# A change to a kernel

A Trainium2 kernel in raw Bass. Each change is traced through the code before it is run; then its result is given, and at the end why.

## The inputs

From the reference program:

~~~python
D_MODEL = 1024
BATCH = 1
SEQ = 256
DEPTH = 2
HEAD_DIM = 64
GROUP_W = D_MODEL // 4
MIX_W = 4 * GROUP_W
DIFF_HEADS = GROUP_W // HEAD_DIM
DIFF_QK_DIM = HEAD_DIM // 2
CONV_W = GROUP_W
CONV_KERNEL = 31
GMLP_HEADS = GROUP_W // HEAD_DIM
GMLP_W = GROUP_W
CHUNK = 128
FOX_HEADS = GROUP_W // HEAD_DIM
FOX_W = GROUP_W
D_FF = ((8 * D_MODEL // 3 + 127) // 128) * 128
Q_BLOCK = 128
N_MOD = 9
EPS = 1e-6
NEG_INF = -1e30
DIFF_Q0 = 0
DIFF_K0 = DIFF_Q0 + DIFF_HEADS * 2 * DIFF_QK_DIM
DIFF_V0 = DIFF_K0 + DIFF_HEADS * 2 * DIFF_QK_DIM
CONV0 = DIFF_V0 + DIFF_HEADS * HEAD_DIM
GMLP0 = CONV0 + 2 * CONV_W
FOX_Q0 = GMLP0 + 2 * GMLP_W
FOX_K0 = FOX_Q0 + FOX_W
FOX_V0 = FOX_K0 + FOX_W
FOX_F0 = FOX_V0 + FOX_W
IN_COLS = FOX_F0 + FOX_HEADS
DIL_GROUPS = ((128, 1), (512, 4), (2048, 16))
HEADS_PER_DIL_GROUP = 4
N_HEADS_A = HEADS_PER_DIL_GROUP * len(DIL_GROUPS)
N_HEADS_B = 6
N_HEADS_C = 6
N_HEADS = N_HEADS_A + N_HEADS_B + N_HEADS_C
MIX_WIDTH = N_HEADS * HEAD_DIM
def setup_inputs(seed=0):
    out = dict(first_inputs(seed))
    for name, value in second_inputs(seed + 1).items():
        if name != "x":
            out[name + "_2"] = value
    return out
def setup_inputs(seed=0):
    import zlib
    import numpy as np
    out = dict(_drawn_inputs(seed))
    spreads = {}
    factors = {'diff_qk_g': 7.763,
     'diff_out_g': 5.028,
     'conv_b': 7.022,
     'conv_norm_g': 5.49,
     'conv_norm_b': 8.0,
     'gmlp_norm_g': 8.0,
     'gmlp_norm_b': 8.0,
     'gmlp_bs': 3.074,
     'fox_qk_g': 8.0}
    for name, (base, spread) in spreads.items():
        noise = np.random.default_rng([zlib.crc32(name.encode()), seed]).standard_normal(out[name].shape)
        drawn = base * np.exp(spread * noise) if base else spread * noise
        out[name] = jnp.asarray(drawn.astype(out[name].dtype))
    for name, factor in factors.items():
        out[name] = (out[name] * factor).astype(out[name].dtype)
    return out
~~~

## The kernel

This version passes the check below. Parts that the changes do not touch are left out, as marked.

~~~python
from contextlib import ExitStack
import math
import numpy as np
import concourse.bass as bass
from concourse import mybir
F32 = mybir.dt.float32
F32R = mybir.dt.float32r
ALU = mybir.AluOpType
ACT = mybir.ActivationFunctionType
AX = mybir.AxisListType
P = 128
D = 1024
S = 256
L = 2
# ... lines 15 to 39 left out
def constant_tables():
    at, parts = {}, []
    def put(name, a):
        at[name] = sum(p.shape[1] for p in parts)
# ... lines 44 to 51 left out
    put("fold", np.concatenate([np.zeros((P, 96)), r[:, None] % 32 == np.arange(32)[None, :], np.zeros((P, 96))], axis=1))
# ... lines 53 to 72 left out
    before = (k < q).astype(np.float32)
    before = np.concatenate([before[:P, :], before[P:, P:]], axis=1)
# ... lines 75 to 81 left out
    init = [0.8 - 0.6 * math.exp(-0.3 * l) for l in range(L)]
    put("lam_init", np.tile([[x, 1 - x] for x in init], (P, 1, 1)).reshape(P, 2 * L))
# ... lines 84 to 91 left out
class Engine:
    def __init__(self, e, own, plan, old):
        self.e, self.own, self.plan, self.old = e, own, plan, old
        self.part, self.layer, self.count = "pre", None, {}
    def layers(self, block):
        for layer in range(L):
# ... lines 98 to 100 left out
        self.layer = None
# ... lines 102 to 108 left out
    def step(self, mark=None, sem=None, by=1):
        s = sem or self.own
# ... lines 111 to 120 left out
    def at(self, mark=None):
# ... lines 122 to 129 left out
    def _chunks(self, phase, n, one, two):
        layer = self.layer or 0
        return n + (layer * one if phase in ONE else L * one + layer * two)
    def split_chunk(self, phase, i):
        return self._chunks(phase, SPLIT_START[phase] + i, SPLIT_CHUNKS["one"], SPLIT_CHUNKS["two"])
    def freed(self, phase, i, before=False):
# ... lines 136 to 166 left out
def ada_chunk(phase, step, layer):
    c = ADA_AT.get((phase, step))
    if c is None or c >= ADA_CHUNKS and layer + 1 == L:
# ... lines 170 to 174 left out
        layer, c = layer - 1, c + ADA_CHUNKS
# ... lines 176 to 189 left out
def between_heads():
    halves_ = iter([(p, half) for p in range(BEFORE_HEADS, 30) for half in range(2)])
    return [tuple(next(halves_) for _ in range(n)) for n in (3,) * 4 + (2,) * 7 + (1,) * 8]
Z2_BETWEEN = between_heads()
AFTER_F2, AFTER_DN = ("f1", "z2 0"), ("z2 1", "final")
# ... lines 195 to 228 left out
def place_heads(heads):
# ... lines 230 to 237 left out
        before = last.get((kind, i))
        last[kind, i] = frees
        return i, before
    for u, h in enumerate(heads):
        h.u, h.pair = u, u // 2
        if h.kind == "stick":
            h.sb = [take("stick banks", 4, f"copied {h.name} 0")]
            h.tp = [take("tp", SLOTS, f"sp {h.name}"), take("tp", SLOTS, f"arg {h.name}")]
# ... lines 246 to 260 left out
def build(nc, dram, out, at, old):
    plan = Plan()
    with ExitStack() as ctx:
        def sb(name, *shape, dtype=F32):
            return ctx.enter_context(nc.sbuf_tensor(name, [P, *shape], dtype))
        def sem(name):
            return ctx.enter_context(nc.semaphore(name))
# ... lines 268 to 272 left out
        hn, hn_lo = sb("hn", KT, S, dtype=F32R), sb("hn_lo", KT, S, dtype=F32R)
        square, square_sum = sb("square", 2, S), sb("square_sum", S)
        rstd = sb("rstd", S)
        n_const = dram["constants"].shape[1]
        const = sb("const", n_const)
        mod = sb("mod", MOD_TILES)
        der = sb("der", 64)
        cond = sb("cond", KT)
        norm2 = sb("norm2", 40)
        stat = sb("stat", 4, 16)
        small = sb("small", 64)
        ident_r, unseen = sb("ident_r", P, dtype=F32R), sb("unseen", P, dtype=F32R)
        arena_start = sb("arena_start", 80)
        arena = sb("arena", ARENA)
        arena_at = nc.sbuf_base - 4 * ARENA
        def rounded(name, start, *dims):
            assert start + int(np.prod(dims)) <= ARENA
            return nc.alloc_sbuf_tensor_at(name, [P, *dims], dtype=F32R, offset=arena_at + 4 * start)
        def view(start, *dims):
            n = int(np.prod(dims))
            assert start + n <= ARENA
            v = arena[:, start:start + n]
            names = " ".join(f"d{i}" for i in range(len(dims)))
            if len(dims) == 1:
                return v
            return v.rearrange(f"p ({names}) -> p {names}", **{f"d{i}": d for i, d in enumerate(dims[1:], 1)})
        act_tmp = view(ARENA - 1024, 2, 512)
        ada_acc = view(ARENA - 2048, 2, ADA_COLS)
        ada_columns = view(ARENA - 2048, sum(n for _, n in ADA_BATCHES) * 16)
        wf_hi, wf_lo = rounded("wf_hi", 0, KT, P), rounded("wf_lo", KT * P, KT, P)
        wf_parts = rounded("wf_parts", 2 * KT * P, 2, 4 * KT)
        par_at = ARENA - 2048 - L * N_PAR
        par_all = view(par_at, L, N_PAR)
        ada = view(0, 2, 8, ADA_COLS)
        first_ada = (view(0, 8, ADA_COLS), view(4096, 8, ADA_COLS), view(12288, 8, ADA_COLS), view(16384, 4, ADA_COLS),
                     ring[:, 3].rearrange("p (k a) n -> p k (a n)", a=2))
        ada_row = act_tmp[0:1]
        gated = rounded("gated", 8192, FT, 2, S)
        x_rows, x_squares = view(8192 + 2048, 2, D), view(8192 + 2048, KT, S)
        tile1, turned1 = view(0, SLOTS, SCW), view(SLOTS * SCW, SLOTS, SCW)
        o = 2 * SLOTS * SCW
        place = {}
        for name, dims in (("qd", (8, S)), ("kd", (2, S)), ("vd", (2, S)), ("qf", (4, S)), ("kf", (2, S)),
                           ("vf", (2, S)), ("mix", (8, S)), ("fa", (4, S)), ("fb", (S,)), ("yp", (2, 288)), ("cv", (2, S)),
                           ("u", (2, S)), ("vg", (2, S)), ("ft", (3, S)), ("od", (2, S)),
                           ("cg", (2, S)), ("cd", (2, S)), ("qs", (2, 2 * S)), ("rr", (2, 2 * S))):
            place[name] = view(o, *dims)
            o += int(np.prod(dims))
        assert o <= par_at, o
        qd, kd, vd, qf, kf, vf, mix, fa, fb, yp, cv, u_, vg, ft, od, cg, cd, qs, rr = place.values()
        rows = view(8192, L, P)
        rows_cw = view(8192 + 256, L, P)
        rows_ws = view(8192 + 512, L, 4, P)
        rows_n2 = view(8192 + 1536, P)
        rows_c = view(8192 + 1664, P)
        q2 = view(0, 24, S)
        k2 = view(6144, 12, S)
        v2 = view(9216, 2, MIXW2)
        gates = view(12288, 24, S)
        o2 = view(18432, KT, S)
        merged = view(9216, KT, S)
        up2 = rounded("up2", 0, 32, 2, S)
        tile2, turned2 = view(20480, SLOTS, SCW), view(20480 + SLOTS * SCW, SLOTS, SCW)
        by_cos = view(20480, 2, S)
        result, result_rows = view(16384, KT, S), view(0, 2, D)
        def tab(name, n=P, off=0):
            return const[:, at[name] + off:at[name] + off + n]
        ident, ones = tab("ident"), tab("ones")
        norm_total, norm_rstd = bank[:, 4, 0:S], bank[:, 4, S:2 * S]
        normed = bank[:, 5:7, 0:S]
        eps = tab("eps", 1)
        tensor_done, scalar_done = sem("tensor_done"), sem("scalar_done")
        vector_done, pool_done = sem("vector_done"), sem("pool_done")
        weights_used = sem("weights_used")
        silu_done, relu_done = sem("silu_done"), sem("relu_done")
        parts_done = sem("parts_done")
        weights_rounded, weights_split = sem("weights_rounded"), sem("weights_split")
        weights_free = [sem(f"weights_free_{i}") for i in range(RING)]
        weights_in = [sem(f"weights_in_{i}") for i in range(RING)]
        ada_in = [sem("ada_in_0"), sem("ada_in_1")]
        first_ada_in = [sem(f"first_ada_in_{i}") for i in range(5)]
        ada_summed, ada_reduced = sem("ada_summed"), sem("ada_reduced")
        x_in, tables_in, rows_in = sem("x_in"), sem("tables_in"), sem("rows_in")
        params_in, stored = sem("params_in"), sem("stored")
        passed = [sem("tensor_passed"), sem("vector_passed"), sem("sync_passed")]
        def done_by(mark):
            return {"turned": tensor_done, "arg": tensor_done, "out": tensor_done, "copied": scalar_done,
                    "max": vector_done, "sp": vector_done, "neg": vector_done}[mark.split()[0]]
        block = ctx.enter_context(nc.Block())
        assert L == 2
# ... lines 363 to 369 stand in the diff
            eng = Engine(sp, weights_used, plan, old)
            sp.dma_start(x_rows,
                         dram["x"][0].rearrange("(t p) d -> p t d", p=P)).then_inc(x_in, 16)
            def ada_source(layer, c, k0=0, nk=KT):
                return dram["ada_w"][layer, k0 * P:(k0 + nk) * P, c * ADA_COLS:(c + 1) * ADA_COLS] \
                    .rearrange("(k p) n -> p k n", p=P)
            def ada_fill(layer, c):
                n = ada_sums(layer, c)
                if (layer, c) == (0, ADA_FIRST + 1):
                    sp.wait_ge(tensor_done, eng.at("first ada 1"))
                else:
                    sp.wait_ge(ada_summed, n - 1)
                sp.sem_inc(passed[2], 1)
                sp.dma_start(ada[:, c % 2], ada_source(layer, c)).then_inc(ada_in[c % 2], 16)
            def load(dst, src):
                sp.dma_start(dst, src).then_inc(rows_in, 16)
                n_rows[0] += 1
            for c in range(2):
                sp.dma_start(first_ada[c], ada_source(0, c)).then_inc(first_ada_in[c], 16)
            for l in range(L):
                for r, name in ((R_ADA_B, "ada_b"), (R_CONV_B, "conv_b"), (R_CONV_G, "conv_norm_g"),
                                (R_CONV_NB, "conv_norm_b")):
                    src = dram[name][l].rearrange("(k p) -> k p", p=P)
                    load(rows[r:r + src.shape[0], l], src)
                load(rows[R_NORM_G:R_NORM_G + 24, l], dram["norm_g"][l].rearrange("a (k p) -> (a k) p", p=P))
                for r, src, n in ((R_DQ, dram["diff_qk_g"][l, 0:1], 4), (R_DK, dram["diff_qk_g"][l, 1:2], 4),
                                  (R_FQ, dram["fox_qk_g"][l, 0:1], 2), (R_FK, dram["fox_qk_g"][l, 1:2], 2),
                                  (R_DO, dram["diff_out_g"][l:l + 1], 2)):
                    w = P // n
                    load(rows[r:r + 1, l].rearrange("o (a b) -> o a b", a=n),
                         src.rearrange("o (a b) -> o a b", a=1).to_broadcast([1, n, w]))
                load(rows_cw[0:62, l], dram["conv_w"][l].rearrange("j (t p) -> (j t) p", p=P))
                load(rows_ws[:, l], dram["gmlp_ws"][l].rearrange("h t s -> t h s"))
            load(rows_n2[0:16], dram["norm_mix_2"].rearrange("l (k p) -> (l k) p", p=P))
            load(rows_n2[16:32], dram["norm_mlp_2"].rearrange("l (k p) -> (l k) p", p=P))
            load(rows_n2[32:40], dram["norm_final_2"].rearrange("(k p) -> k p", p=P))
            sp.dma_start(first_ada[2], ada_source(0, 2)).then_inc(first_ada_in[2], 16)
            def fill(phase, i, nk, *sources):
                s = slot_of(phase, i)
                sp.wait_ge(weights_free[s], eng.freed(phase, i, before=True))
                sp.sem_inc(passed[2], 1)
                k = 0
                for src in sources:
                    n = src.shape[1]
                    assert k + n <= nk
                    sp.dma_start(ring[:, s, k:k + n, :], src).then_inc(weights_in[s], 16)
                    k += n
            def chunk(w, layer, k0, nk, col):
                return w[layer, k0 * P:(k0 + nk) * P, col:col + 256].rearrange("(k p) n -> p k n", p=P)
            def param_loads():
# ... lines 420 to 427 stand in the diff
                    load(par_all[:, l, O_FB:O_FB + 4], dram["fox_fb"][l:l + 1].to_broadcast([P, 4]))
                    load(par_all[:, l, O_LAM:O_LAM + 128],
                         dram["diff_lambda"][l:l + 1].rearrange("o a b -> o (a b)").to_broadcast([P, 128]))
                    yield
                    bs = par_all[:, l, O_BS:O_BS + 256].rearrange("p (i t) -> p i t", i=2)
                    for j in range(4):
                        load(bs[64 * (j % 2):64 * (j % 2) + 64, j // 2],
                             dram["gmlp_bs"][l, j:j + 1].to_broadcast([64, P]))
                    yield
                    for k, name in ((0, "gmlp_norm_g"), (1, "gmlp_norm_b")):
                        load(par_all[:, l, O_GG + k * 256:O_GG + (k + 1) * 256],
                             dram[name][l:l + 1].to_broadcast([P, 256]))
                    yield
                    load(par_all[:, l, O_WF:O_WF + 32].rearrange("p (k h) -> p k h", k=KT),
                         dram["w_in"][l, :, FOX_F0:FOX_F0 + 4].rearrange("(k p) h -> p k h", p=P))
                    yield
            params = param_loads()
            fill("f1in", 0, 8, chunk(dram["ffn1_w_in"], 0, 0, 8, 0))
            for half in range(2):
# ... lines 447 to 454 stand in the diff
                                continue
                        if s == "f1" and layer == 0 and (p, r) == (1, 1):
                            sp.wait_ge(tensor_done, eng.at("first ada row 3"))
                        fill(s + "in", 2 * p + r, 8, chunk(w_in, layer, 0, 8, 256 * p + r * D_FF))
                    of = ada_chunk(s + "in", p, layer)
                    if of:
                        ada_fill(*of)
                for i in range(16):
# ... lines 463 to 468 stand in the diff
                ffn("f1", dram["ffn1_w_in"], dram["ffn1_w_out"], layer)
                for _, chunks, col, _ in Z_UNITS:
                    for j, i in enumerate(chunks):
                        nk = 8 // len(chunks)
                        fill("z", i, nk, chunk(dram["w_in"], layer, nk * j, nk, col))
                for i in range(4):
                    fill("o", i, 8, chunk(dram["w_out"], layer, 0, 8, 256 * i))
                ffn("f2", dram["ffn2_w_in"], dram["ffn2_w_out"], layer)
            for layer in eng.layers("two"):
                for _, chunks, col, _ in Z2_UNITS:
                    for j, i in enumerate(chunks):
                        nk = 8 // len(chunks)
                        fill("z2", i, nk, chunk(dram["w_in_2"], layer, nk * j, nk, col))
                for i in range(4):
                    fill("y", i, 8, chunk(dram["w_out_a_2"], layer, 0, 2, 256 * i),
                         chunk(dram["w_out_b_2"], layer, 0, 3, 256 * i), chunk(dram["w_out_c_2"], layer, 0, 3, 256 * i))
                for i in range(4):
                    fill("wo", i, 8, chunk(dram["w_o_2"], layer, 0, 8, 256 * i))
                for i in range(16):
                    fill("up", i, 8, chunk(dram["w_up_2"], layer, 0, 8, 256 * i))
                for i in range(16):
                    k0, nk = DN_PARTS[i % 4]
                    fill("dn", i, nk, chunk(dram["w_down_2"], layer, k0, nk, 256 * (i // 4)))
            for t in range(2):
                for j in range(2):
                    sp.wait_ge(scalar_done, eng.at(f"result {t} {j}"))
                    sp.dma_start(out[0, t * P:(t + 1) * P, 512 * j:512 * (j + 1)],
                                 result_rows[:, t, 512 * j:512 * (j + 1)]).then_inc(stored, 16)
            sp.wait_ge(stored, 64)
        @block.gpsimd
        def _(pool):
            eng = Engine(pool, pool_done, plan, old)
            def split(phase, i):
                r, q = slot_of(phase, i), split_slot(phase, i)
                for half, done in enumerate((weights_split, weights_free[r])):
                    k0, n = halves(phase, i)[half]
                    ks = slice(half * 4, half * 4 + n)
                    pool.wait_ge(weights_rounded, eng.split_chunk(phase, i) * 2 + half + 1)
                    pool.tensor_tensor(w_lo[:, q, ks], ring[:, r, k0:k0 + n], w_hi[:, q, ks], ALU.subtract) \
                        .then_inc(done, 1)
            for layer in eng.layers("one"):
                for phase in ("f1in", "f1out", "z", "f2in", "f2out"):
                    for i in range(ONE[phase]):
                        split(phase, i)
            for layer in eng.layers("two"):
                for phase in ("z2", "up", "dn"):
                    for i in range(TWO[phase]):
                        split(phase, i)
            eng._close()
        @block.tensor
        def _(pe):
            eng = Engine(pe, tensor_done, plan, old)
            mm = pe.matmul
            for slot in weights_free:
                pe.sem_inc(slot, 1)
            pe.sem_inc(weights_used, eng.step(None, weights_used, 4))
            def turn(dst, src, mark=None):
                n = src.shape[0]
                i = pe.transpose(dst, src, ident[0:n, 0:n])
                if mark:
                    i.then_inc(tensor_done, eng.step(mark))
            def terms(out, w, w_lo, x, x_lo, token_major, start, stop):
                for i, (a, b) in enumerate(((w, x), (w, x_lo), (w_lo, x))):
                    if token_major:
                        a, b = b, a
                    last = mm(out, a, b, start=start and i == 0, stop=stop and i == 2)
                return last
            def half_ready(phase, i, half):
                if half == 0:
                    pe.wait_ge(weights_split, eng.split_chunk(phase, i) + 1)
                else:
                    pe.wait_ge(weights_free[slot_of(phase, i)], eng.freed(phase, i))
            def product(phase, chunks, outs, token_major=False, free=(), first=None, part=(0, 1)):
                for by, mark in free:
                    pe.wait_ge(by, eng.at(mark))
                def cols(c):
                    return (slice(0, 256), slice(c * P, (c + 1) * P)) if token_major \
                        else (slice(c * P, (c + 1) * P), slice(0, S))
                for i in chunks:
                    q = split_slot(phase, i)
                    for half, (k0, n) in enumerate(halves(phase, i)):
                        if half not in part:
                            continue
                        half_ready(phase, i, half)
                        for k in range(n if first else 0):
                            kx, kw = k_tiles(phase, i)[0] + k0 + k, half * 4 + k
                            pe.wait_ge(scalar_done, eng.at(f"hi {first} {kx}"))
                            for c in range(2):
                                ws = cols(c)[0]
                                mm(outs[c], w_hi[:, q, kw, ws], hn[:, kx], start=kx == 0 and c == 0, stop=False)
                                mm(outs[c], w_lo[:, q, kw, ws], hn[:, kx], start=False, stop=False)
                            pe.wait_ge(vector_done, eng.at(f"split {first} {kx}"))
                            for c in range(2):
                                last = mm(outs[c], w_hi[:, q, kw, cols(c)[0]], hn_lo[:, kx],
                                          start=False, stop=kx == KT - 1 and c == 1)
                        for c, k in [] if first else [(c, k) for c in range(2) for k in range(n)]:
                            ws, xs = cols(c)
                            kx, kw = k_tiles(phase, i)[0] + k0 + k, half * 4 + k
                            last = terms(outs[c], w_hi[:, q, kw, ws], w_lo[:, q, kw, ws], hn[:, kx, xs],
                                         hn_lo[:, kx, xs], token_major, kx == 0 and c == 0, kx == KT - 1 and c == 1)
                        last.then_inc(weights_used, eng.step(f"used {phase} {i}" if half else
                                                             f"half used {phase} {i}", weights_used))
            def out_product(phase, chunks, x, outs, done, free, last_x):
                total = sum(k_tiles(phase, i)[1] for i in chunks)
                for i in chunks:
                    q = split_slot(phase, i)
                    if last_x and i == chunks[-1]:
                        pe.wait_ge(parts_done, eng.at(last_x))
                    for half, (k0, n) in enumerate(halves(phase, i)):
                        half_ready(phase, i, half)
                        for c in range(2):
                            if i == chunks[0] and half == 0:
                                for by, mark in free[c:c + 1]:
                                    pe.wait_ge(by, eng.at(mark))
                            ws = slice(c * P, (c + 1) * P)
                            for k in range(n):
                                kx, kw = k_tiles(phase, i)[0] + k0 + k, half * 4 + k
                                last = terms(outs[c], w_hi[:, q, kw, ws], w_lo[:, q, kw, ws], x[:, kx, 0], x[:, kx, 1],
                                             False, kx == 0, kx == total - 1)
                            if c == 1:
                                last.then_inc(weights_used, eng.step(f"used {phase} {i}" if half else
                                                                     f"half used {phase} {i}", weights_used))
                            elif half and i == chunks[-1]:
                                last.then_inc(tensor_done, eng.step(done))
            def plain_product(phase, i, x, outs, done, ks=(), free=(), ready={}, begun=()):
                s = slot_of(phase, i)
                ks = ks or [k for k in range(KT) if k not in begun]
                ends = len(ks) + len(begun) == KT
                for c in range(2):
                    for by, mark in free[c:c + 1]:
                        pe.wait_ge(by, eng.at(mark))
                    if c == 0:
                        pe.wait_ge(weights_in[s], eng.arrived(phase, i))
                    for j, k in enumerate(ks):
                        if c == 0 and k in ready:
                            pe.wait_ge(vector_done, eng.at(ready[k]))
                        last = mm(outs[c], ring[:, s, k, c * P:(c + 1) * P], x[:, k, :],
                                  start=not begun and j == 0, stop=ends and j == len(ks) - 1)
                    if ends and c == 1:
                        last.then_inc(weights_free[s], 1)
                    elif ends:
                        last.then_inc(tensor_done, eng.step(done))
            def norm_sum(n):
                pe.wait_ge(vector_done, eng.at(f"added {n} 5"))
                mm(norm_total, ones, square_sum[:], start=True, stop=False)
                for k in (6, 7):
                    pe.wait_ge(scalar_done, eng.at(f"square {n} {k}"))
                    last = mm(norm_total, ones, square[:, k % 2], start=False, stop=(k == 7))
                last.then_inc(tensor_done, eng.step(f"sum {n}"))
            def ada_reduce(layer, c):
                n, col = ada_sums(layer, c), ada_column(c)
                pe.wait_ge(ada_summed, n + 1)
                for j in range(4):
                    js = slice(j * P, (j + 1) * P)
                    last = mm(bank[:, 7, col + j:col + j + 1], ada_acc[:, n % 2, js], ones[:, 0:1], start=True, stop=True)
                last.then_inc(ada_reduced, 1)
            def ada_fold(layer, batch):
                c, n = ADA_BATCHES[batch]
# ... lines 627 to 632 stand in the diff
                for q in range(4):
                    last = mm(bank[:, 7, 4 * c:4 * (c + n)], tab("fold", P, 96 - 32 * q), sums[:, q],
                              start=(q == 0), stop=(q == 3))
                last.then_inc(ada_reduced, 1)
            pe.wait_ge(tables_in, 32)
            turn(bank[:, 4, 0:KT], rows_c[0:KT], "c turned")
            pe.wait_ge(x_in, 16)
            for k in range(KT):
                for t in range(2):
                    turn(bank[:, k // 2, (k % 2) * S + t * P:(k % 2) * S + (t + 1) * P], x_rows[:, t, k * P:(k + 1) * P],
                         f"x turned {k // 2}" if k % 2 and t else None)
            pe.wait_ge(scalar_done, eng.at("x squares"))
            for k in range(KT):
                last = mm(norm_total, ones, x_squares[:, k], start=(k == 0), stop=(k == KT - 1))
            last.then_inc(tensor_done, eng.step("sum f1"))
            def ada_product(c, parts):
                k = 0
                for i, nk in parts:
                    pe.wait_ge(first_ada_in[i], 16)
                    for j in range(nk):
                        last = mm(bank[0:1, 1, :], cond[:, k:k + 1], first_ada[i][:, j], start=(k == 0), stop=(k == KT - 1))
                        k += 1
                last.then_inc(tensor_done, eng.step(f"first ada row {c}"))
            def ada_turn(c):
                pe.wait_ge(scalar_done, eng.at(f"ada row {c}"))
                col = ada_column(c)
                for j in range(4):
                    last = mm(bank[:, 7, col + j:col + j + 1], ada_row[:, c // 2, j * P:(j + 1) * P], ones[0:1, 0:1],
                              start=True, stop=True)
                last.then_inc(tensor_done, eng.step(f"first ada {c}"))
            ada_product(1, ((1, 8),))
            pe.wait_ge(rows_in, 16 * n_rows_total)
            for l in range(L):
                turn(bank[:, 5, l * P:l * P + N_ROWS], rows[0:N_ROWS, l])
                turn(bank[:, 5, 256 + l * 64:256 + l * 64 + 62], rows_cw[0:62, l])
            turn(bank[:, 5, 384:424], rows_n2[0:40], "rows turned")
            for l in range(L):
                for j in range(4):
                    turn(bank[:, 6 * l, j * P:(j + 1) * P], rows_ws[:, l, j], f"ws turned {l}" if j == 3 else None)
            ada_turn(1)
            ada_reduce(0, 0)
            ada_product(3, ((3, 4), (4, 4)))
            ada_reduce(0, 2)
            ada_turn(3)
            def ffn(s, layer, following):
                for p in range(PAIRS):
                    for r in range(2):
                        b = bank[:, 2 * (p % 2) + r].rearrange("p (c s) -> p c s", c=2)
                        free = ((silu_done, f"{s} hi {p - 2}") if r else (parts_done, f"{s} gated {p - 2}"),)
                        product(s + "in", (2 * p + r,), (b[:, 0], b[:, 1]), first=s if p == r == 0 else None,
                                free=free if p >= 2 else ())
                    if (s, p) in (("f1", 9), ("f2", 8)):
                        ada_fold(layer, 0 if s == "f1" else 2)
                for g in range(4):
                    out_product(s + "out", tuple(range(4 * g, 4 * g + 4)), gated,
                                (bank[:, out_bank(g, 0), 0:S], bank[:, out_bank(g, 1), 0:S]), f"{s} out {g}",
                                ((vector_done, f"h {following} {2 * g - 4}"), (vector_done, f"h {following} {2 * g - 3}"))
                                if g >= 2 else ((parts_done, f"{s} gated {PAIRS - 2}"),) if g == 0 else (),
                                f"{s} gated {PAIRS - 1}" if g == 0 else None)
            def stick_scores(b, q, k):
                mm(b[:, 0:256], k[:, 0:P], q, start=True, stop=False, skip_group_check=True)
                mm(b[:, 256:384], k[:, P:S], q[:, P:S], start=False, stop=False, skip_group_check=True)
                for c0 in (0, 256):
                    last = mm(b[:, c0:c0 + P], ident_r[:], unseen[:], start=False, stop=c0 > 0, skip_group_check=True)
                return last
            def scores(hd, q, k, maps=(0, 1)):
                for m, (qi, ki, _, _) in enumerate(hd.maps):
                    if m not in maps:
                        continue
                    sbk, free = hd.sb[m]
                    if free:
                        pe.wait_ge(done_by(free), eng.at(free))
                    b = bank[:, sbk]
                    if hd.kind == "stick":
                        last = stick_scores(b, q[:, qi], k[:, ki])
                    else:
                        fox = hd.kind == "fox"
                        for c0, c1, n in ((0, P, P), (P, SCW, S)):
                            qq = slice(0, P) if c0 == 0 else slice(P, S)
                            last = mm(b[:, c0:c1], q[:, qi, qq], k[:, ki, 0:n], start=True, stop=not fox)
# ... lines 713 to 715 left out
            def turned(hd, q, k, tile):
                if hd.kind == "stick":
                    b, sp_ = bank[:, hd.sb[0][0]], tile[:, hd.tp[1][0], :]
                    pe.wait_ge(vector_done, eng.at(f"sp {hd.name}"))
# ... lines 720 to 759 left out
            for layer in eng.layers("one"):
                par = par_all[:, layer]
                if layer:
                    norm_sum("f1")
                ffn("f1", layer, "z")
                norm_sum("z")
                ada_fold(layer, 1)
                if layer == 0:
                    pe.wait_ge(params_in, 16 * n_params_total)
# ... lines 769 to 928 left out
        def _(act):
            eng = Engine(act, scalar_done, plan, old)
            f = act.activation
            def load(dst, src):
                act.dma_start(dst, src).then_inc(tables_in, 16)
            load(const[:, 0:first_table], dram["constants"][:, 0:first_table])
            load(rows_c[0:KT], dram["c"].rearrange("o (k p) -> (o k) p", p=P))
# ... lines 936 to 1090 left out
            norm_root("f1")
# ... lines 1092 to 1094 left out
            for layer in eng.layers("one"):
                par = par_all[:, layer]
                if layer:
                    squares_and_norm("f1", "f1in", 0)
                else:
                    norm("f1", "f1in", 0, begun=True, late=((4, 0), (7, 1)))
                ffn("f1", "z")
# ... lines 1102 to 1261 left out
        assert n_params[0] == n_params_total and n_rows[0] == n_rows_total, (n_params, n_rows)
        @block.vector
        def _(dve):
# ... lines 1265 to 1310 left out
            for l in range(L):
# ... lines 1312 to 1316 left out
            for l in range(L):
# ... lines 1318 to 1346 left out
            def ffn(s, gate_at, layer, following):
# ... lines 1348 to 1361 left out
                if s == "f1":
# ... lines 1363 to 1380 left out
            def maxima(hd, tile, maps=(0, 1, 2)):
                st = stat[:, hd.u % 4]
                if hd.kind == "stick":
# ... lines 1384 to 1387 left out
                    stt(sp_, bank[:, hd.sb[0][0], 0:SCW], 0.0, t, ALU.max, ALU.add) \
                        .then_inc(vector_done, eng.step(f"sp {hd.name}"))
# ... lines 1390 to 1478 left out
            for layer in eng.layers("one"):
# ... lines 1480 to 1484 left out
                scale_norm("f1", lambda k: col(der, k), 0)
                ffn("f1", 16, layer, "z")
                dve.wait_ge(vector_done, eng.at())
                gated_scale(8, 32, R_NORM_G + 8).then_inc(vector_done, eng.step())
                if layer == 0:
                    dve.wait_ge(params_in, 16 * n_params_total)
# ... lines 1491 to 1622 left out
            for layer in eng.layers("two"):
# ... lines 1624 to 1706 left out
                for g in range(4):
                    if g:
                        add_squares(AFTER_DN[layer], g - 1)
                    for c in range(2):
# ... lines 1711 to 1717 left out
                        if layer + 1 == L:
# ... lines 1719 to 1723 left out
def kernel(**inputs):
    import concourse.bacc as bacc
    from concourse.bass_utils import run_bass_kernel_spmd
    table, at = constant_tables()
    arrays = {name: np.ascontiguousarray(inputs[name]) for name in IN_NAMES}
    arrays["constants"] = table
    def program(old):
        nc = bacc.Bacc("TRN2", target_bir_lowering=False, num_devices=1)
        dram = {n: nc.dram_tensor(f"in_{n}", a.shape, mybir.dt.from_np(a.dtype), kind="ExternalInput").ap()
                for n, a in arrays.items()}
        out = nc.dram_tensor("out_0", (1, S, D), F32, kind="ExternalOutput").ap()
        return nc, build(nc, dram, out, at, old)
# ... lines 1736 to 1739 left out
~~~

## The check

Each version is built for the chip and then run in the instruction-level simulator with its race detector on. The run must end, and the outputs must be finite and agree with the reference within bounds. A version can fail by a data race, a semaphore race, a deadlock, NaN or inf, wrong values, a read of memory that it has not written, or a refusal by the build. The simulator fills memory that was never written with NaN and refuses most reads of bytes that still belong to an earlier tile.

## Change 1, to the kernel above

~~~diff
--- before.py
+++ after.py
@@ -363,7 +363,7 @@
         n_rows = [0]
         n_rows_total = L * (4 + 1 + 5 + 1 + 1) + 3
         n_params = [0]
-        n_params_total = 2 + L * (1 + 4 + 2 + 1 + 1)
+        n_params_total = 3 + L * (1 + 4 + 2 + 1 + 1)
         first_table = at["mix_seen"] + P
         @block.sync
         def _(sp):
@@ -420,8 +420,9 @@
                 def load(dst, src):
                     sp.dma_start(dst, src).then_inc(params_in, 16)
                     n_params[0] += 1
-                middle = (first_table + n_const) // 2
-                for a, b in ((first_table, middle), (middle, n_const)):
+                fold_end = at["fold"] + 224
+                middle = (fold_end + n_const) // 2
+                for a, b in ((first_table, at["fold"]), (fold_end, middle), (middle, n_const)):
                     load(const[:, a:b], dram["constants"][:, a:b])
                     yield
                 for l in range(L):
@@ -447,8 +448,9 @@
                 sp.dma_start(first_ada[3 + half], ada_source(0, 3, 4 * half, 4)).then_inc(first_ada_in[3 + half], 16)
             def ffn(s, w_in, w_out, layer):
                 for p in range(PAIRS):
-                    if s == "f1" and layer == 0 and p > 0:
-                        next(params, None)
+                    if s == "f1" and layer == 0 and p == 1:
+                        sp.dma_start(const[:, at["fold"]:at["fold"] + 224],
+                                     dram["constants"][:, at["fold"]:at["fold"] + 224]).then_inc(tables_in, 16)
                     for r in range(2):
                         if s == "f1" and layer == p == 0:
                             if r == 0:
@@ -463,6 +465,8 @@
                     of = ada_chunk(s + "out", i // 4, layer) if i % 4 == 0 else None
                     if of:
                         ada_fill(*of)
+                    if s == "f1" and layer == 0:
+                        next(params, None)
                     k0, nk = FF_PARTS[i % 4]
                     fill(s + "out", i, nk, chunk(w_out, layer, k0, nk, 256 * (i // 4)))
             for layer in eng.layers("one"):
@@ -627,6 +631,8 @@
                 if batch == 2 and layer + 1 == L:
                     n = 2
                 last_c = c + n - 1
+                if layer == 0 and batch == 0:
+                    pe.wait_ge(tables_in, 48)
                 pe.wait_ge(vector_done, eng.at(f"ada columns {last_c}"))
                 place = c - ADA_FIRST
                 sums = ada_columns[:, 16 * place:16 * (place + n)].rearrange("p (x q) -> p q x", q=4)
~~~

### Trace

1. The hunks, in order.
 - `n_params_total` goes from 2 + 18 = 20 to 3 + 18 = 21.
 - `param_loads` splits the rest of `const` into `(first_table, at["fold"])`, `(fold_end, middle)` and `(middle, n_const)`, and leaves out the 224 fold columns.
 - In `ffn` on the sync engine, `next(params, None)` for p > 0 goes. One DMA of the fold columns at p == 1, layer 0, f1, comes in, adding 16 to `tables_in`.
 - `next(params, None)` now stands before each f1out fill of layer 0.
 - PE `ada_fold` waits for `tables_in` 48 at layer 0, batch 0.

2. Does the count agree? The generator makes 3 table loads. Per layer it then makes 2 (`O_FB`, `O_LAM`), 4 (`gmlp_bs`), 2 (norm g and b) and 1 (`O_WF`), which is 9. The sum is 3 + 18 = 21, equal to `n_params_total`, so the assert on `n_params[0]` holds if the generator is drained.

3. Is it drained? The yields are 3 + 4·2 = 11. The last load comes during the 11th `next`: calls 1 to 3 give the tables, 4 to 7 layer 0, and 8 to 11 layer 1. The f1out loop has i = 0..15, so 16 calls. Load 21 is issued at i = 10, and the calls at i = 11..15 return None. The old code had 10 yields and p = 1..10, also enough. Closed.

4. Can the later loads block? PE waits `params_in, 16 * n_params_total` (336) after `ffn("f1", 0, "z")` and `norm_sum("z")`. SP issues the last load before f1out fill 10. The fills up to there need ring slots that GpSimd frees in f1in and f1out, before that wait. DVE waits at the same place, after `ffn("f1", 16, layer, "z")`. No cycle appears. The `next` also comes after `ada_fill`, whose `ada_summed` wait does not depend on parameters in any printed line.

5. Does the later time overwrite anything? `par_all` starts at `par_at = ARENA - 2048 - L * N_PAR`, below `ada_acc` and above `place`, by `assert o <= par_at`. `gated` covers 8192 to 8192 + 22·2·256 = 19456. The `place` sum gives its end as 2·SLOTS·SCW plus at least 8·256 + 2·256 + 2·256 + 4·256 and so on, a separate range that ends at or below `par_at`. With `tile1` and `turned1` included, the printed widths alone come to 12,096 words beside the tiles. SLOTS and ARENA are left out, so the distance between `gated` and `par_at` is not computed. `up2` ends at 16384. The layer 0 f1 phase already had `gated` and parameters live together at p = 1..10, when gated tiles were being written, and both must persist through f1out. The delay adds no new pair of live regions.

6. Which fold columns are read? `tab("fold", P, 96 - 32 * q)` for q = 0..3 covers offsets 96..223, 64..191, 32..159 and 0..127. The union is 0..223, and the DMA loads 224 columns. The width of `put("fold")` is 96 + 32 + 96 = 224. Exact.

7. Is the split of `const` a partition? It requires `first_table <= at["fold"]`. `first_table` is `at["mix_seen"] + P`, and the `put` of `mix_seen` is in left-out lines. If fold lay below `first_table`, the first slice would run backwards. If the two were equal, it would be empty. The old PE `ada_fold` at p = 9 waits only for `ada columns`, with no printed wait on `params_in`, which would fit a fold inside the first load. The new code fits a fold in the second part, since it gives that table its own DMA and wait. The deciding lines are left out. This remains an open build risk.

8. If fold is in the second part, is its read ordered? The new DMA increments `tables_in`. Two ACT loads give 32 and this one gives 48. Only these three increments are printed, so 48 needs all 16 of each. The Trainium skill's page "DMA: Bandwidth & Descriptors" says only the full count proves that the data landed. PE waits for 48 before the first fold matmul, at f1 p = 9. Later folds are later on PE. The read is closed.

9. Could that wait deadlock? SP issues the DMA at the start of p = 1, before fills 2 and 3. PE cannot reach p = 9 without f1in chunks 2 to 19, whose fills follow it. There is no wait on the DMA itself. Closed.

10. Can `tables_in` 32 now be met by the wrong increments? PE waits `tables_in, 32` at its start, and the fold DMA is a third source. If SP reached p = 1 while one ACT load was outstanding, 16 + 16 from the other load and fold would open the wait. The same DMA page warns of two DMAs in flight on one semaphore. What holds SP back? `fill("f1in", 0, ...)` and fill 1 need only the initial `pe.sem_inc(slot, 1)`, which PE issues before its tables wait. The wait for `first ada row 3` is at (p, r) == (1, 1), after the new DMA, so neither protects.

11. The remaining guard is `ada_fill` at p = 0, from `ada_chunk("f1in", 0, 0)`. `first_ada` holds chunks 0 to 3, so `ADA_FIRST` looks like 4. PE's reduces of chunks 0 and 2 make them sums 0 and 1, so chunk 4 would be sum 2. Its fill would wait `ada_summed` for 1, the sum of chunk 0 into `ada_acc`. That sum presumably uses `cond`, made from `c turned`, which PE issues after `tables_in` 32. SP would then be ordered behind PE's wait, and behind ACT and DVE waits that precede making `cond` and summing. `ADA_AT` is left out, but batch 0 must be summed by p = 9, which favours a first fill at p = 0. This chain closes the suspicion only if that entry exists.

12. Are other late tables read before the new load time? The printed PE and DVE uses after f1 stand behind `params_in`. The printed early uses are `ident` and `ones`. PE's early transposes follow `tables_in` 32. Early reads in ACT or DVE setup are left out, and nothing printed reads a delayed table during f1. The fold operand keeps its fp32 view and shape.

13. Weighing. Counts, drain, fold width and the 48 wait agree. The riskiest new access is the third increment on `tables_in`, which the `ada_summed` wait in `ada_fill` orders if a chunk is filled at p = 0. A semaphore race is the leading failure if not. A backward slice refused by the build comes next in likelihood, though it would be met first. The printed lines establish neither fault, so the forecast is a pass with moderate confidence.

Verdict before the run: it passes the check (chance of passing: 66 in 100).

### Result

The version failed with a semaphore race.

~~~text
SemaphoreRace: SP (I-96) increments semaphore 128:tables_in from 32 to 48 and is not ordered after PE (I-2444)'s wait for it >= 32, which can be met by Activation (I-18186) (incremented it to 16), Activation (I-18187) (incremented it to 32) and also by Activation (I-18187) (incremented it to 32) and this update: on hardware the wait may pass after either.
~~~

## Trying a fix

Step 10 found this fault: SP's fold DMA (I-96) is the third source on `tables_in`, and neither it nor the loads I-18186 and I-18187 is ordered against PE's wait for 32 (I-2444) as step 11 hoped. The fold needs its own semaphore, waited for at 16.

~~~diff
--- before.py
+++ after.py
@@ -355,4 +355,5 @@
         x_in, tables_in, rows_in = sem("x_in"), sem("tables_in"), sem("rows_in")
         params_in, stored = sem("params_in"), sem("stored")
+        fold_in = sem("fold_in")
         passed = [sem("tensor_passed"), sem("vector_passed"), sem("sync_passed")]
         def done_by(mark):
@@ -451,5 +452,5 @@
                     if s == "f1" and layer == 0 and p == 1:
                         sp.dma_start(const[:, at["fold"]:at["fold"] + 224],
-                                     dram["constants"][:, at["fold"]:at["fold"] + 224]).then_inc(tables_in, 16)
+                                     dram["constants"][:, at["fold"]:at["fold"] + 224]).then_inc(fold_in, 16)
                     for r in range(2):
                         if s == "f1" and layer == p == 0:
@@ -633,5 +634,5 @@
                 last_c = c + n - 1
                 if layer == 0 and batch == 0:
-                    pe.wait_ge(tables_in, 48)
+                    pe.wait_ge(fold_in, 16)
                 pe.wait_ge(vector_done, eng.at(f"ada columns {last_c}"))
                 place = c - ADA_FIRST
~~~

With the patch `tables_in` ends at 32 from the two ACT loads, and `fold_in` gets one increment of 16 that PE awaits before its first fold. Nothing else touches `fold_in`, so no other arrival can meet that wait. The patch takes one more semaphore, which should fit. A left-out early read of a table whose load now comes later remains the main risk, with a fault hidden by the first race next. A pass is likely. Chance of passing: 85 in 100.

The patched version passed the check.

The run confirms that a separate count for the fold columns clears the race (not run on a chip). This cures the fault, keeps the later loads and gives up only one more semaphore. The try's "neither it nor the loads I-18186 and I-18187 is ordered against PE's wait" misreads the message, which faults only SP's increment; the two loads are what the wait counts. An SP wait for both loads before the DMA would also serve.

## Why change 1 failed

A wait for at least a count may be met only by the increments meant for it. Another increment is safe when it is ordered after the wait, or after the increments that the wait counted; the fold increment had neither order. The Trainium skill's page "DMA: Bandwidth & Descriptors" gives the same hazard for two DMAs in flight on one semaphore.

Before the change the two ACT loads were the only printed increments of `tables_in`, so 32 meant that both had landed. With the third, PE may pass while one ACT load is outstanding and transpose `rows_c` or use `ident` too early. On a chip the early pass is possible, so stale or unwritten table bytes could be read; such harm was not run.

The trace in hindsight. Step 10 named the exact fault: "16 + 16 from the other load and fold would open the wait". Step 11 then closed it only on condition of an assumed `ada_fill` at p = 0, with the sum "presumably" using `cond`. Nothing printed puts such a fill there, or orders its `ada_summed` wait after PE's wait or after both ACT loads. The message shows that whatever order the left-out lines give was not enough. Step 13 rightly named a semaphore race as the leading failure, but it leaned on that unproved order and so forecast a pass; with no printed order it should have forecast this race.

Step 7's feared refusal by the build did not occur: the patched version keeps the same split and builds. Steps 2, 3, 6 and 9 hold. Step 5's figure of 12,096 words is wrong: the printed widths in `place` sum to 14,912 words beside the tiles. Its "a separate range" is not shown either: `place` is too wide to end at or below 8192, where `gated` starts, and whether it begins at or above 19456 depends on `SLOTS`, which is left out. Neither slip has a part in this failure.

When a change adds an increment to a semaphore that already has a wait below the new total, and that increment could stand in for one that the wait counts, show from printed lines that the increment is ordered after that lower wait, or after the increments that the wait counts; otherwise count it as a semaphore race.
